# A change to a kernel

A Trainium2 kernel in Tile for eight cores. Each change is traced through the code before it is run; then its result is given, and at the end why.

## The inputs

From the reference program:

~~~python
D_MODEL = 1024
BATCH = 1
SEQ = 1024
DEPTH = 1
GRID_W = 64
CTX_LEN = 256
DA_HEADS = 4
DA_HEAD_DIM = 64
DA_V_DIM = 2 * DA_HEAD_DIM
DA_WIDTH = DA_HEADS * DA_V_DIM
HG_HEADS = 4
HG_HEAD_DIM = 128
HG_WIDTH = HG_HEADS * HG_HEAD_DIM
MIX_WIDTH = DA_WIDTH + HG_WIDTH
IN_WIDTH = 3 * DA_WIDTH + 5 * HG_WIDTH
SPLITS = (DA_WIDTH, 2 * DA_WIDTH, 3 * DA_WIDTH, 3 * DA_WIDTH + HG_WIDTH,
          3 * DA_WIDTH + 2 * HG_WIDTH, 3 * DA_WIDTH + 3 * HG_WIDTH, 3 * DA_WIDTH + 4 * HG_WIDTH)
CTX_KV_END = 3 * DA_WIDTH + 3 * HG_WIDTH
CTX_SPLITS = (DA_WIDTH, 2 * DA_WIDTH, 2 * DA_WIDTH + HG_WIDTH, 2 * DA_WIDTH + 2 * HG_WIDTH)
CHUNK = 64
Q_BLOCK = 128
N_EXPERTS = 16
CAPACITY_FACTOR = 2
EXPERT_FF = 1024
ROPE_THETA = 10000.0
NORM_EPS = 1e-6
kernel_name = "hybrid_diffattn_hgrn2_ecmoe_dit_layer"
_drawn_inputs = setup_float32
def setup_float32(seed: int = 0) -> dict:
    key = jax.random.key(0)
    ks = jax.random.split(key, 24)
    D = D_MODEL
    def nrm(k, shape, scale):
        return jax.random.normal(k, shape, jnp.float32) * scale
    return {
        "x": nrm(ks[0], (BATCH, SEQ, D), 1.0),
        "c": nrm(ks[1], (BATCH, D), 1.0),
        "ctx": nrm(ks[2], (BATCH, CTX_LEN, D), 1.0),
        "c_ctx": nrm(ks[3], (D,), 1.0),
        "w_ada": nrm(ks[4], (DEPTH, D, 6 * D), 0.5 * D ** -0.5),
        "b_ada": nrm(ks[5], (DEPTH, 6 * D), 0.02),
        "norm_pre_mix": 1.0 + nrm(ks[6], (DEPTH, D), 0.05),
        "norm_post_mix": 1.0 + nrm(ks[7], (DEPTH, D), 0.05),
        "norm_pre_ffn": 1.0 + nrm(ks[8], (DEPTH, D), 0.05),
        "norm_post_ffn": 1.0 + nrm(ks[9], (DEPTH, D), 0.05),
        "w_in": nrm(ks[10], (DEPTH, D, IN_WIDTH), D ** -0.5),
        "da_lambda_q1": nrm(ks[11], (DEPTH, DA_HEAD_DIM), 0.1),
        "da_lambda_k1": nrm(ks[12], (DEPTH, DA_HEAD_DIM), 0.1),
        "da_lambda_q2": nrm(ks[13], (DEPTH, DA_HEAD_DIM), 0.1),
        "da_lambda_k2": nrm(ks[14], (DEPTH, DA_HEAD_DIM), 0.1),
        "da_subln": 1.0 + nrm(ks[15], (DEPTH, DA_V_DIM), 0.05),
        "hg_lower_bound": nrm(ks[16], (DEPTH + 1, 2, HG_WIDTH), 0.5),
        "hg_norm": 1.0 + nrm(ks[17], (DEPTH, HG_HEAD_DIM), 0.05),
        "w_out": nrm(ks[18], (DEPTH, MIX_WIDTH, D), MIX_WIDTH ** -0.5),
        "w_router": nrm(ks[19], (DEPTH, D, N_EXPERTS), D ** -0.5),
        "w_gate": nrm(ks[20], (DEPTH, N_EXPERTS, D, EXPERT_FF), D ** -0.5),
        "w_up": nrm(ks[21], (DEPTH, N_EXPERTS, D, EXPERT_FF), D ** -0.5),
        "w_down": nrm(ks[22], (DEPTH, N_EXPERTS, EXPERT_FF, D), EXPERT_FF ** -0.5),
    }
def setup_float32(seed=0):
    import zlib
    import numpy as np
    out = dict(_drawn_inputs(seed))
    spreads = {}
    factors = {'norm_post_ffn': 3.816,
     'da_lambda_k1': 2.731,
     'da_lambda_q2': 3.598,
     'da_lambda_k2': 4.412,
     'da_subln': 2.896}
    for name, (base, spread) in spreads.items():
        noise = np.random.default_rng([zlib.crc32(name.encode()), seed]).standard_normal(out[name].shape)
        drawn = base * np.exp(spread * noise) if base else spread * noise
        out[name] = jnp.asarray(drawn.astype(out[name].dtype))
    for name, factor in factors.items():
        out[name] = (out[name] * factor).astype(out[name].dtype)
    return out
def setup_inputs():
    return {k: jnp.asarray(v).astype(jnp.bfloat16) for k, v in setup_float32(0).items()}
~~~

## The kernel

This version passes the check below. Parts that the changes do not touch are left out, as marked.

~~~python
import numpy as np
import ml_dtypes
from concourse import mybir
import concourse.bass as bass
from concourse.kernels.custom_comms.mesh import (
    tile_mesh_allgather_device,
    tile_mesh_alltoall_device,
)
dt = mybir.dt
Alu = mybir.AluOpType
AF = mybir.ActivationFunctionType
AX = mybir.AxisListType
F16, F32, BF = dt.float16, dt.float32, dt.bfloat16
RG = [list(range(8))]
# ... lines 15 to 22 left out
def _tables():
# ... lines 24 to 29 left out
    sgn = np.concatenate([-np.ones(16), np.ones(16), -np.ones(16), np.ones(16)])
    sin = sin * sgn[None]
    cs = np.stack([np.concatenate([cos, cos], 1).T, np.concatenate([sin, sin], 1).T], 1)
    rope = cs.astype(np.float16)
    c4 = cs.reshape(128, 2, 8, 2, 64)
    ropeq = np.stack([c4[:, :, :, d].reshape(128, 2, 512) for d in range(2)]).astype(np.float16)
    ident = np.eye(128)
# ... lines 37 to 47 left out
def kernel(tc, ins, outs):
    nc = tc.nc
    V, A, G, T = nc.vector, nc.scalar, nc.gpsimd, nc.tensor
    pid = nc.partition_id()
    hd = pid // 2
    dr = pid % 2
# ... lines 54 to 62 left out
    with ExitStack() as st:
        P = st.enter_context(tc.sbuf_pool(name="persist", bufs=1))
        W = st.enter_context(tc.sbuf_pool(name="wts", bufs=1, side="right"))
        phP = ExitStack()
        PS = phP.enter_context(tc.psum_pool(name="ps", bufs=2))
        def big(name, dtype=F32):
            n = 1536 if dtype == F32 else 3072
            return PS.tile([128, n], dtype, name=name, tag="big")
        def small(name, dtype=F32):
            n = 512 if dtype == F32 else 1024
            return PS.tile([128, n], dtype, name=name, tag="s")
# ... lines 74 to 81 left out
        id32 = P.tile([128, 128], F32, name="id32")
        idb = P.tile([128, 128], BF, name="idb")
        sgn = P.tile([128, 4], F32, name="sgn")
# ... lines 85 to 87 left out
        cols = P.tile([128, 84], F32, name="cols")
        ident, perm, tri, iot = (c16[:, i * 128 : (i + 1) * 128] for i in range(4))
# ... lines 90 to 97 left out
        phI = ExitStack()
# ... lines 99 to 104 left out
        xown = P.tile([128, 1024], BF, name="xown")
# ... lines 106 to 124 left out
        win = {}
        late = []
        def winload(n, off):
            win[n] = A0.tile([128, 8, 128], BF, name="w_" + n)
# ... lines 129 to 135 left out
        wr = P.tile([128, 8, 16], BF, name="wr")
        nc.sync.dma_start(out=wr[:], in_=ins["w_router"][0].rearrange("(k p) x -> p k x", p=128))
        def sigmoid_chain(dst, src, scale=-1.0):
            A.activation(dst, src, AF.Exp, scale=scale)
            V.tensor_scalar(out=dst, in0=dst, scalar1=1e18, scalar2=None, op0=Alu.min)
            A.activation(dst, dst, AF.Ln, bias=1.0)
            A.activation(dst, dst, AF.Exp, scale=-1.0)
        csg = X0.tile([128, 2], F32, name="csg")
        cs16 = A0.tile([128, 2], F16, name="cs16")
        sigmoid_chain(csg[:], cin[:])
        V.tensor_tensor(out=cs16[:], in0=csg[:], in1=cin[:], op=Alu.mult)
# ... lines 147 to 158 left out
        V.tensor_scalar(out=xro[:], in0=xown[:], scalar1=rx[:, 0:1], scalar2=None, op0=Alu.mult)
        V.tensor_scalar(out=xco[:], in0=xcown[:], scalar1=rx[0:32, 1:2], scalar2=None, op0=Alu.mult)
# ... lines 161 to 184 left out
        V.tensor_copy(out=cols[:], in_=pc[:, 0:84])
# ... lines 186 to 190 left out
        V.tensor_scalar(out=b1[:], in0=cols[:, 40:48], scalar1=1.0, scalar2=None, op0=Alu.add)
# ... lines 192 to 194 left out
        V.tensor_reduce(out=mA[:].rearrange("p a b -> p (a b)"), in_=recv32[0][:, :, 320:352].rearrange("p r x -> p x r"), axis=AX.X, op=Alu.add)
        bcc = lambda a: a.unsqueeze(1).to_broadcast([128, 2, 8])
        V.tensor_tensor(out=gs1[:], in0=mA[:, 8:16, :].rearrange("p k c -> p c k"), in1=bcc(b1[:]), op=Alu.add)
        V.tensor_tensor(out=gs1[:], in0=gs1[:], in1=bcc(cols[:, 0:8]), op=Alu.mult)
        V.tensor_tensor(out=sh1[:], in0=mA[:, 0:8, :].rearrange("p k c -> p c k"), in1=bcc(cols[:, 32:40]), op=Alu.add)
        hT = A0.tile([128, 8, 1280], F16, name="hT")
        ev = None
        for k in range(8):
            src = recv[k // 4][:, :, (k % 4) * 160 : (k % 4) * 160 + 160]
            dst = hT[:, k, 256:1280].rearrange("p (r t) -> p r t", t=128)
            V.tensor_scalar(
                out=hT[:, k, 0:256].rearrange("p (r t) -> p r t", t=32), in0=src[:, :, 128:160], scalar1=gs1[:, 1, k : k + 1],
                scalar2=sh1[:, 1, k : k + 1], op0=Alu.mult, op1=Alu.add,
            )
            if k % 2 == 0:
                i_ = V.tensor_scalar(
                    out=dst, in0=src[:, :, 0:128], scalar1=gs1[:, 0, k : k + 1], scalar2=sh1[:, 0, k : k + 1], op0=Alu.mult, op1=Alu.add,
                )
                ev, last_h = ev or i_, i_
            else:
                A.activation(dst, src[:, :, 0:128], AF.Identity, bias=sh1[:, 0, k : k + 1], scale=gs1[:, 0, k : k + 1])
        hTo = P.tile([128, 8, 128], F16, name="hTo")
        for k in range(8):
            G.tensor_scalar(
                out=hTo[:, k], in0=mine[k // 4][:, (k % 4) * 160 : (k % 4) * 160 + 128], scalar1=gs1[:, 0, k : k + 1], scalar2=sh1[:, 0, k : k + 1], op0=Alu.mult, op1=Alu.add,
            )
        late.append(winload("q", hd * 128))
        wvi = A0.tile([128, 8, 256], BF, name="wvi")
        late.append(nc.sync.dma_start(out=wvi[:, :, 0:128], in_=wv[:, :, bass.ds(hd * 128 + 1024, 128)]))
        late.append(nc.sync.dma_start(out=wvi[:, :, 128:256], in_=wv[:, :, bass.ds(hd * 128 + 2560, 128)]))
        rope = A0.tile([128, 2, 1024], F16, name="rope")
        late.append(nc.sync.dma_start(out=rope[:], in_=rope_d[:, :, :]))
        ropeq = A0.tile([128, 2, 512], F16, name="ropeq")
        late.append(nc.sync.dma_start(out=ropeq[:], in_=ropeq_d.rearrange("d p c t -> p d c t")[:, bass.ds(dr, 1)].rearrange("p d c t -> p (d c) t")))
        late.append(winload("hq", hd * 128 + 3072))
        wa2 = W.tile([128, 8192], BF, name="wa2", tag="w_gate0")
        late.append(nc.sync.dma_start(out=wa2[:, 0:4096], in_=ins["w_ada"][0, bass.ds(pid * 128, 128), 2048:6144]))
        wg_in = wa2[:, 4096:8192].rearrange("p (k x) -> p k x", k=8)
        late.append(nc.sync.dma_start(out=wg_in, in_=wv[:, :, 3584:4096]))
        def wload(pool, n, e_, tag=None):
            w_ = pool.tile([128, 8, 1024], BF, name=f"{n}{e_}", tag=tag or f"{n}{e_}")
            src = ins["w_out"][0] if n == "w_out" else ins[n][0, e_]
            src = src.rearrange("(k p) f -> p k f", p=128)
            for q_ in range(2):
                i_ = nc.sync.dma_start(out=w_[:, 4 * q_ : 4 * q_ + 4], in_=src[:, 4 * q_ : 4 * q_ + 4])
                late.append(i_)
            return w_
        wo = wload(W, "w_out", 0)
        for i_ in late:
            after(i_, ev)
        phX.close()
        SEG = ((0, 512), (512, 512), (1024, 256))
        H0 = phA.enter_context(tc.sbuf_pool(name="pH", bufs=1, reuse_waits="tile"))
        def mm(ps, w, lo, n, ks=range(8)):
            for k in ks:
                for o in range(0, n, 512):
                    w_ = min(512, n - o)
# ... lines 252 to 261 stand in the diff
        V.tensor_scalar(out=lbc[:, 0:1], in0=lbc[:, 0:1], scalar1=1e18, scalar2=1.0, op0=Alu.min, op1=Alu.add)
# ... lines 263 to 369 stand in the diff
                for i in range(4):
# ... lines 371 to 399 stand in the diff
        def S(i, sub):
            sps = aS[i, sub] = big("sps")
# ... lines 402 to 409 stand in the diff
            nm = aM[i, sub] = H0.tile([128, 1], F32, name="nm", tag="nm", bufs=3)
            V.tensor_scalar(out=nm[:], in0=mx[:], scalar1=-0.125, scalar2=None, op0=Alu.mult)
        def EX(i, sub):
            p16 = H0.tile([128, 1280], F16, name="p16", tag="p16", bufs=4)
            sm = H0.tile([128, 1], F32, name="sm", tag="sm", bufs=4)
            aP[i, sub] = p16, sm
            A.activation(p16[:], aS[i, sub][:, 0:1280], AF.Exp, bias=aM[i, sub][:, 0:1], scale=0.125, accum_out=sm[:])
        def SM(i, sub):
            sm = aP[i, sub][1]
            V.reciprocal(out=sm[:], in_=sm[:])
            if sub == 1:
                V.tensor_tensor(out=sm[:], in0=sm[:], in1=lam[:, 2:3], op=Alu.mult)
            d_ = aG[i, sub] = H0.tile([128, 128], F16, name="dg", tag="dg", bufs=4)
            V.tensor_scalar(out=d_[:], in0=ident, scalar1=sm[:, 0:1], scalar2=None, op0=Alu.mult)
        def AP(i, seg):
            if seg == 0:
                aT[i] = H0.tile([128, 1280], F16, name="aT", tag="aT", bufs=2)
            lo, n = SEG[seg]
            aps = small("aps")
# ... lines 429 to 444 stand in the diff
            pn = small("pn")
            T.matmul(pn[:], lhsT=ones16[:], rhs=osq_[:], start=True, stop=True)
            rn = H0.tile([128, 512], F32, name="rn")
            rsqrt(rn[:], pn[:], 1.0 / 128, rn[:])
            V.scalar_tensor_tensor(out=sda[:].rearrange("p a b -> p (a b)"), in0=oda[:], scalar=sub8[:, 0:1], in1=rn[:], op0=Alu.mult, op1=Alu.mult)
            tile_mesh_alltoall_device(tc, rda[:], sda[:], replica_groups=RG)
        pdf = pdS[:].rearrange("p a b c -> p (a b) c")
        nslot = [m + dr * (31 - 2 * m) for m in range(32)]
        at = lambda t_, m: t_[:, bass.ds(nslot[m], 1), :].rearrange("p a b -> p (a b)")
        ch_m = iter(range(31))
        def CH(n=1):
# ... lines 456 to 586 stand in the diff
                T.matmul(pO[:, i * 128 : i * 128 + 128], lhsT=vi[:, 2 + blk, 128:256], rhs=scT[:, blk * 128 : blk * 128 + 128], start=True, stop=False)
                for j in range(4):
# ... lines 589 to 595 stand in the diff
        inp = lambda k: rda[:, 2 * k : 2 * k + 2, :].rearrange("p a b -> p (a b)") if k < 4 else yin[:, (k - 4) * 128 : (k - 3) * 128]
        osum = Q0.tile([128, 512], F32, name="osum")
        yin = Q0.tile([128, 512], F16, name="yin")
        osq = Q0.tile([128, 512], BF, name="osq")
        rr = Q0.tile([128, 512], F32, name="rr", tag="t4", bufs=3)
        yps = big("yps")
        yT = big("yT")
        def ytok(ks):
            for k in ks:
                for g in range(2):
                    T.matmul(yps[:, g * 512 : g * 512 + 512], lhsT=inp(k), rhs=wo[:, k, g * 512 : g * 512 + 512], start=(k == 0), stop=(k == 7))
        def ychan(ks):
            for k in ks:
                for d in range(8):
                    T.matmul(yT[:, d * 128 : d * 128 + 128], lhsT=wo[:, k, d * 128 : d * 128 + 128], rhs=inp(k), start=False, stop=(k == 7 and d % 4 == 3))
        for g in range(2):
            T.matmul(yT[:, g * 512 : g * 512 + 512], lhsT=ident, rhs=zer[:], start=True, stop=False)
        wps = small("wps")
        for i in range(5):
            T.matmul(wps[:], lhsT=ident, rhs=shg[:, 0:4].rearrange("p a b -> p (a b)"), start=True, stop=True)
        ev = V.tensor_tensor(
            out=osum[:].rearrange("p (a b) -> p a b", a=4), in0=rhg[:, 0:8:2, :], in1=rhg[:, 1:8:2, :], op=Alu.add
        )
        A.activation(osq[:], osum[:], AF.Square)
        V.tensor_tensor(out=osum[:], in0=osum[:], in1=sg[:], op=Alu.mult)
        ytok(range(4))
        pss = small("pss")
# ... lines 623 to 625 left out
        V.tensor_tensor(out=yin[:], in0=rr[:], in1=osum[:], op=Alu.mult)
# ... lines 627 to 629 left out
        wt[("w_gate", 1)] = wload(Q0, "w_gate", 1)
        for i_ in late:
            after(i_, ev)
        st2 = Q0.tile([128, 8], F32, name="st2")
        yT32 = Q0.tile([128, 1024], F32, name="yT32", tag="t4", bufs=3)
        yb = Q0.tile([128, 1024], F32, name="yb", tag="t4", bufs=3)
        for g in range(2):
            c_, d_ = slice(g * 512, g * 512 + 512), slice(512 - g * 512, 1024 - g * 512)
            A.activation(junk[:, c_], yps[:, c_], AF.Square, accum_out=st2[:, g : g + 1])
            V.tensor_tensor(out=yb[:, d_], in0=yps[:, d_], in1=bc[0][:, d_], op=Alu.mult)
        V.tensor_tensor(out=st2[:, 0:1], in0=st2[:, 0:1], in1=st2[:, 1:2], op=Alu.add)
        rsqrt(st2[:, 1:2], st2[:, 0:1], 1.0 / 1024, st2[:, 2:3])
        x1 = Q0.tile([128, 1024], F32, name="x1")
        A.activation(yT32[:, 0:512], yT[:, 0:512], AF.Copy)
        A.activation(yT32[:, 512:1024], yT[:, 512:1024], AF.Copy)
        for g in range(2):
            c_ = slice(g * 512, g * 512 + 512)
            V.scalar_tensor_tensor(out=x1[:, c_], in0=yb[:, c_], scalar=st2[:, 1:2], in1=xown[:, c_], op0=Alu.mult, op1=Alu.add)
            A.activation(junk[:, c_], x1[:, c_], AF.Square, accum_out=st2[:, 3 + g : 4 + g])
        V.tensor_tensor(out=st2[:, 3:4], in0=st2[:, 3:4], in1=st2[:, 4:5], op=Alu.add)
# ... lines 650 to 654 left out
        V.scalar_tensor_tensor(out=lg[:], in0=ply[:, 0:16], scalar=st2[:, 1:2], in1=lgab[:, 0:16], op0=Alu.mult, op1=Alu.add)
        V.scalar_tensor_tensor(out=lg[:], in0=lg[:], scalar=st2[:, 5:6], in1=lgab[:, 16:32], op0=Alu.mult, op1=Alu.add)
        sm2 = Q0.tile([128, 4], F32, name="sm2")
        V.tensor_reduce(out=sm2[:, 0:1], in_=lg[:], axis=AX.X, op=Alu.max, negate=True)
# ... lines 659 to 662 left out
        V.reciprocal(out=sm2[:, 2:3], in_=sm2[:, 1:2])
# ... lines 664 to 677 left out
        V.tensor_scalar(out=naf[:], in0=afm[:], scalar1=-(1.0 + 2.0**-23), scalar2=-1e-37, op0=Alu.mult, op1=Alu.add)
# ... lines 679 to 715 left out
        V.tensor_tensor(out=sl[:].rearrange("p a b -> p (a b)"), in0=pp[:, 0:16], in1=mk[:].rearrange("p a b -> p (a b)"), op=Alu.mult)
        V.tensor_scalar(out=sl[:], in0=sl[:], scalar1=-1.0, scalar2=None, op0=Alu.add)
# ... lines 718 to 738 left out
        TQ = 32
# ... lines 740 to 746 left out
        def gate_up(e_, g):
            wg, wu, _ = wts(e_)
# ... lines 749 to 753 left out
            i_ = A.activation(sgm[:], pG[:, 0:512], AF.Silu)
            V.tensor_tensor(out=hid[e_][:, g * 512 : g * 512 + 512], in0=sgm[:], in1=pG[:, 512:1024], op=Alu.mult)
            return i_
        def turn(e_, small=small):
# ... lines 758 to 766 left out
        def down(e_, g):
# ... lines 768 to 771 left out
            o_ = yo[e_][:, g * 512 : g * 512 + 512]
# ... lines 773 to 777 left out
        def sc(q_, d2, on_act):
# ... lines 779 to 788 left out
            o_ = fs[:, :, d2 * 2 : d2 * 2 + 2].rearrange("p r d t -> p d r t")
            i_ = pf_[:].rearrange("p (d r t) -> p d r t", d=2, r=8)
# ... lines 791 to 799 left out
        def fin_a(q_):
# ... lines 801 to 806 left out
            src = pz[:, 0:256].rearrange("p (d t) -> p d t", t=TQ)
# ... lines 808 to 831 left out
        V.tensor_copy(out=afb[:], in_=afm[:])
# ... lines 833 to 836 left out
        V.tensor_copy(out=asl[:], in_=pa[:, 0:2])
# ... lines 838 to 843 left out
        PT = st.enter_context(tc.psum_pool(name="pt", bufs=8, reuse_waits="tile"))
        def tb(name, dtype=F32):
            return PT.tile([128, 512 if dtype == F32 else 1024], dtype, name=name, tag="b")
        with tc.manual_schedule(engines={mybir.EngineType.PE, mybir.EngineType.Activation, mybir.EngineType.DVE}):
# ... lines 848 to 876 left out
~~~

## The check

Each version is built for the chip and then run in the instruction-level simulator with its race detector on. The run must end, and the outputs must be finite and agree with the reference within bounds. A version can fail by a data race, a semaphore race, a deadlock, NaN or inf, wrong values, a read of memory that it has not written, or a refusal by the build. The simulator fills memory that was never written with NaN and refuses most reads of bytes that still belong to an earlier tile. Tile gives a tile its slot at its first write; tiles of one tag take their slots in the order in which the code first writes them, while other ready work may be reordered; a deadlock over slots is found when the kernel is built.

## Change 1, to the kernel above

~~~diff
--- before.py
+++ after.py
@@ -252,10 +252,12 @@
                     T.matmul(ps[:, o : o + w_], lhsT=w[:, k, :], rhs=hT[:, k, lo + o : lo + o + w_], start=(k == 0), stop=(k == 7))
         msk = H0.tile([128, 512], dt.uint16, name="msk")
         nc.gpsimd.dma_start(out=msk[:], in_=mask_d.rearrange("d p f -> p d f")[:, bass.ds(dr, 1), :].rearrange("p d f -> p (d f)"))
-        zps, kps = big("zps"), big("kps")
-        for ks in (range(4), range(4, 8)):
-            mm(zps, win["f"], 0, 1280, ks)
-            mm(kps, win["k"], 0, 1280, ks)
+        scT = H0.tile([128, 1024], F16, name="scT")
+        G.memset(scT[:], 0.0)
+        one32 = H0.tile([128, 128], F32, name="one32")
+        G.memset(one32[:], 1.0)
+        wr32 = H0.tile([128, 8, 16], F32, name="wr32")
+        G.tensor_copy(out=wr32[:], in_=wr[:])
         lbc = P.tile([128, 3], F32, name="lbc")
         V.tensor_tensor(out=lbc[:, 0:1], in0=cols[:, 83:84], in1=cols[:, 82:83], op=Alu.subtract)
         A.activation(lbc[:, 0:1], lbc[:, 0:1], AF.Exp)
@@ -263,107 +265,91 @@
         V.reciprocal(out=lbc[:, 0:1], in_=lbc[:, 0:1])
         V.tensor_scalar(out=lbc[:, 1:2], in0=lbc[:, 0:1], scalar1=-1.0, scalar2=1.0, op0=Alu.mult, op1=Alu.add)
         V.tensor_scalar(out=lbc[:, 2:3], in0=lbc[:, 0:1], scalar1=1.0, scalar2=-1.0, op0=Alu.mult, op1=Alu.add)
-        e = H0.tile([128, 1284], F32, name="e", tag="f32", bufs=3)[:, 0:1280]
-        sigmoid_chain(e[:], zps[:, 0:1280])
+        zps, kps = big("zps"), big("kps")
+        f32t = lambda name: H0.tile([128, 1284], F32, name=name, tag="f32", bufs=3)
         kT = H0.tile([128, 1280], F16, name="kT")
         kraw = H0.tile([128, 1024], F16, name="kraw", tag="kq")
-        A.activation(kraw[:], kps[:, 256:1280], AF.Copy)
-        V.tensor_copy(out=kT[:, 0:256], in_=kps[:, 0:256])
-        lf = H0.tile([128, 1284], F32, name="lf", tag="f32", bufs=3)[:, 0:1280]
-        A.activation(lf[:], e[:], AF.Ln, bias=lbc[:, 0:1], scale=lbc[:, 1:2])
+        qraw = H0.tile([128, 512], F16, name="qraw", tag="qo")
+        qT = H0.tile([128, 512], F16, name="qT")
         kk = H0.tile([128, 1280], F16, name="kk")
-        lfs = H0.tile([128, 1284], F32, name="lfs", tag="f32", bufs=3)
-        V.memset(lfs[:, 0:2], 0.0)
-        V.memset(lfs[:, 1282:1284], 0.0)
-        V.tensor_scalar(out=lfs[:, 2:1282], in0=lf[:], scalar1=-5.4, scalar2=sgn[:, 0:1], op0=Alu.max, op1=Alu.mult)
         zero = P.tile([128, 1], F32, name="zero")
         V.memset(zero[:], 0.0)
         E = H0.tile([128, 1282], F32, name="E")
-        V.tensor_tensor_scan(out=E[:], data0=lfs[:, bass.ds(1 - dr, 1282)], data1=zero[:, 0:1].to_broadcast([128, 1282]), initial=0.0, op0=Alu.add, op1=Alu.add)
-        G.tensor_scalar(out=kk[:], in0=e[:], scalar1=lbc[:, 2:3], scalar2=lbc[:, 1:2], op0=Alu.mult, op1=Alu.add)
-        qps = small("qps")
+        vi = H0.tile([128, 10, 256], F16, name="vi")
         hTq = hT[:, :, 256:1280].rearrange("p k (j t) -> p k j t", t=128)
-        for k in range(8):
-            T.matmul(qps[:, 0:512], lhsT=win["q"][:, k, :], rhs=hTq[:, k, :, bass.ds(dr * 64, 64)], start=(k == 0), stop=(k == 7))
-        qraw = H0.tile([128, 512], F16, name="qraw", tag="qo")
-        A.activation(qraw[:], qps[:, 0:512], AF.Copy)
-        def rope_apply(dst, raw, cs, sn):
+        r3 = lambda a: a.rearrange("p (n c) -> p n c", c=32)
+        El = r3(E[:, 257:1281])
+        ropes = {}
+        def rope_a(key, raw, cs, sn):
             pr = small("pr")
             T.matmul(pr[:], lhsT=perm, rhs=raw, start=True, stop=True)
             t1 = H0.tile([128, 512], F16, name="rt1", tag="rt1", bufs=2)
             t2 = H0.tile([128, 512], F16, name="rt2", tag="rt2", bufs=2)
+            G.tensor_tensor(out=t2[:], in0=raw, in1=cs, op=Alu.mult)
             V.tensor_tensor(out=t1[:], in0=pr[:], in1=sn, op=Alu.mult)
-            G.tensor_tensor(out=t2[:], in0=raw, in1=cs, op=Alu.mult)
+            ropes[key] = t1, t2
+        def rope_b(key, dst):
+            t1, t2 = ropes[key]
             V.tensor_tensor(out=dst, in0=t1[:], in1=t2[:], op=Alu.add)
-        qT = H0.tile([128, 512], F16, name="qT")
-        rope_apply(qT[:], qraw[:], ropeq[:, 0], ropeq[:, 1])
-        for i in range(2):
-            rope_apply(kT[:, 256 + 512 * i : 768 + 512 * i], kraw[:, 512 * i : 512 * i + 512], rope[:, 0, 512 * i : 512 * i + 512], rope[:, 1, 512 * i : 512 * i + 512])
-        pm2 = small("pm2")
-        for ch in range(16, 48):
-            T.matmul(pm2[:, ch - 16 : ch - 15], lhsT=wa2[:, (ch - 16) * 128 : (ch - 15) * 128], rhs=cs16[:, 0:1], start=True, stop=True)
+        pvt = {}
+        def PV(tt):
+            if tt % 2 == 0:
+                pvt[tt // 2] = small("pv")
+            pv = pvt[tt // 2]
+            o = (tt % 2) * 256
+            for k in range(8):
+                T.matmul(pv[:, o : o + 256], lhsT=hT[:, k, tt * 128 : tt * 128 + 128], rhs=wvi[:, k, :], start=(k == 0), stop=(k == 7))
+        def VE(t2):
+            A.activation(vi[:, t2 * 2 : t2 * 2 + 2, :].rearrange("p a b -> p (a b)"), pvt[t2][:], AF.Copy)
         modB = A0.tile([128, 32], F32, name="modB")
         modBall = A0.tile([128, 8, 32], F32, name="modBall")
-        V.tensor_copy(out=modB[:], in_=pm2[:, 0:32])
-        tile_mesh_allgather_device(tc, modBall[:], modB[:], "R p f -> S p R f", replica_groups=RG)
         mB = P.tile([128, 32], F32, name="mB")
-        V.tensor_reduce(out=mB[:], in_=modBall[:].rearrange("p r x -> p x r"), axis=AX.X, op=Alu.add)
-        V.tensor_tensor(out=mB[:], in0=mB[:], in1=cols[:, 48:80], op=Alu.add)
-        vi = H0.tile([128, 10, 256], F16, name="vi")
-        for g5 in range(2):
-            pv = big("pv")
-            for i in range(5):
+        sg = P.tile([128, 512], F16, name="sg")
+        pgs = H0.tile([128, 512], F32, name="pgs")
+        def MODB():
+            pm2 = small("pm2")
+            for ch in range(16, 48):
+                T.matmul(pm2[:, ch - 16 : ch - 15], lhsT=wa2[:, (ch - 16) * 128 : (ch - 15) * 128], rhs=cs16[:, 0:1], start=True, stop=True)
+            V.tensor_copy(out=modB[:], in_=pm2[:, 0:32])
+            tile_mesh_allgather_device(tc, modBall[:], modB[:], "R p f -> S p R f", replica_groups=RG)
+        def MODSUM():
+            V.tensor_reduce(out=mB[:], in_=modBall[:].rearrange("p r x -> p x r"), axis=AX.X, op=Alu.add)
+            V.tensor_tensor(out=mB[:], in0=mB[:], in1=cols[:, 48:80], op=Alu.add)
+        def PG():
+            pg = small("pg")
+            for h in range(4):
                 for k in range(8):
-                    tt = g5 * 5 + i
-                    T.matmul(pv[:, i * 256 : i * 256 + 256], lhsT=hT[:, k, tt * 128 : tt * 128 + 128], rhs=wvi[:, k, :], start=(k == 0), stop=(k == 7))
-            A.activation(vi[:, g5 * 5 : g5 * 5 + 5, :].rearrange("p a b -> p (a b)"), pv[:, 0:1280], AF.Copy)
-        sg = P.tile([128, 512], F16, name="sg")
-        pg = small("pg")
-        for h in range(4):
-            for k in range(8):
-                T.matmul(pg[:, h * 128 : h * 128 + 128], lhsT=wg_in[:, k, h * 128 : h * 128 + 128], rhs=hTo[:, k, :], start=(k == 0), stop=(k == 7))
-        pgs = H0.tile([128, 512], F32, name="pgs")
-        A.activation(pgs[:], pg[:], AF.Copy)
-        r3 = lambda a: a.rearrange("p (n c) -> p n c", c=32)
-        El = r3(E[:, 257:1281])
+                    T.matmul(pg[:, h * 128 : h * 128 + 128], lhsT=wg_in[:, k, h * 128 : h * 128 + 128], rhs=hTo[:, k, :], start=(k == 0), stop=(k == 7))
+            A.activation(pgs[:], pg[:], AF.Copy)
         prv = H0.tile([128, 32], F32, name="prv")
         end = H0.tile([128, 32], F32, name="end")
         ectx = H0.tile([128, 1], F32, name="ectx")
         gch = H0.tile([128, 32], F32, name="gch")
+        gct = H0.tile([128, 32], F32, name="gct")
         kw = H0.tile([128, 1280], F16, name="kw")
-        V.tensor_copy(out=prv[:], in_=E[:, bass.ds(dr * 33 + 256, 993)][:, 0:993:32])
-        V.tensor_copy(out=end[:], in_=E[:, bass.ds(288 - dr * 31, 993)][:, 0:993:32])
-        V.tensor_copy(out=ectx[:], in_=E[:, bass.ds(256 - dr * 255, 1)])
-        x32 = H0.tile([128, 1284], F32, name="x32", tag="f32", bufs=3)[:, 0:1024]
         xw = H0.tile([128, 1280], F16, name="xw", tag="xw", bufs=2)
-        A.activation(xw[:, 0:256], E[:, 1:257], AF.Exp, bias=ectx[:, 0:1], scale=-1.0)
-        V.tensor_tensor(out=r3(x32[:]), in0=end[:].unsqueeze(2).to_broadcast([128, 32, 32]), in1=El, op=Alu.subtract)
-        A.activation(xw[:, 256:1280], x32[:], AF.Exp)
-        V.tensor_tensor(out=kw[:], in0=kk[:], in1=xw[:], op=Alu.mult)
-        V.tensor_tensor(out=gch[:], in0=end[:], in1=prv[:], op=Alu.subtract)
-        A.activation(gch[:], gch[:], AF.Exp)
-        gct = H0.tile([128, 32], F32, name="gct")
-        V.tensor_scalar(out=gct[:], in0=gch[:, ::-1], scalar1=sgn[:, 1:2], scalar2=None, op0=Alu.mult)
-        V.scalar_tensor_tensor(out=gct[:], in0=gch[:], scalar=sgn[:, 2:3], in1=gct[:], op0=Alu.mult, op1=Alu.add)
         kTok = H0.tile([128, 10, 128], F16, name="kTok")
-        for g in range(2):
-            pk = small("pk", F16)
+        hq = H0.tile([128, 1024], F16, name="hq")
+        Sall = H0.tile([128, 32, 128], F16, name="Sall")
+        pdS = H0.tile([128, 8, 4, 128], F16, name="pdS")
+        pkt = {}
+        def PK(g):
+            pk = pkt[g] = small("pk", F16)
             for i in range(5):
                 T.transpose(pk[:, i * 128 : i * 128 + 128], kw[:, (g * 5 + i) * 128 : (g * 5 + i) * 128 + 128], ident)
-            V.tensor_copy(out=kTok[:, g * 5 : g * 5 + 5, :].rearrange("p a b -> p (a b)"), in_=pk[:, 0:640])
-        hq = H0.tile([128, 1024], F16, name="hq")
+        def KTOK(g):
+            V.tensor_copy(out=kTok[:, g * 5 : g * 5 + 5, :].rearrange("p a b -> p (a b)"), in_=pkt[g][:, 0:640])
         def HQ(g):
             hqps = small("hqps")
             mm(hqps, win["hq"], 256 + 512 * g, 512)
             A.activation(hq[:, g * 512 : g * 512 + 512], hqps[:], AF.Copy)
-        HQ(0)
-        Sall = H0.tile([128, 32, 128], F16, name="Sall")
-        ps0 = small("ps0")
-        for i in range(2):
-            T.matmul(ps0[:, 0:128], lhsT=kTok[:, i, :], rhs=vi[:, i, 128:256], start=(i == 0), stop=(i == 1))
-        V.tensor_copy(out=Sall[:, bass.ds(31 * dr, 1), :].rearrange("p a b -> p (a b)"), in_=ps0[:, 0:128])
-        pdS = H0.tile([128, 8, 4, 128], F16, name="pdS")
-        for g in range(2):
+        def S0():
+            ps0 = small("ps0")
+            for i in range(2):
+                T.matmul(ps0[:, 0:128], lhsT=kTok[:, i, :], rhs=vi[:, i, 128:256], start=(i == 0), stop=(i == 1))
+            V.tensor_copy(out=Sall[:, bass.ds(31 * dr, 1), :].rearrange("p a b -> p (a b)"), in_=ps0[:, 0:128])
+        pdt = {}
+        def PD(g):
             pdb = big("pdb")
             pds = small("pds")
             for j in range(4):
@@ -371,29 +357,26 @@
                     r0, tt = 32 * j, 2 + g * 4 + i
                     o_ = pdb[:, j * 512 + i * 128 : j * 512 + i * 128 + 128] if j < 3 else pds[:, i * 128 : i * 128 + 128]
                     T.matmul(o_, lhsT=kTok[r0 : r0 + 32, tt, :], rhs=vi[r0 : r0 + 32, tt, 128:256], start=True, stop=True, tile_position=(r0, 0))
-            big_o, big_i = pdS[:, g * 4 : g * 4 + 4, 0:3, :].rearrange("p a j b -> p j a b"), pdb[:].rearrange("p (j a b) -> p j a b", j=3, b=128)
-            sm_o, sm_i = pdS[:, g * 4 : g * 4 + 4, 3, :], pds[:].rearrange("p (a b) -> p a b", b=128)
-            if g == 0:
-                A.activation(big_o, big_i, AF.Copy)
-                V.tensor_copy(out=sm_o, in_=sm_i)
+            pdt[g] = (
+                (pdS[:, g * 4 : g * 4 + 4, 0:3, :].rearrange("p a j b -> p j a b"), pdb[:].rearrange("p (j a b) -> p j a b", j=3, b=128)),
+                (pdS[:, g * 4 : g * 4 + 4, 3, :], pds[:].rearrange("p (a b) -> p a b", b=128)),
+            )
+        def PDE(g, part, on_act):
+            o_, i_ = pdt[g][part]
+            if on_act:
+                A.activation(o_, i_, AF.Copy)
             else:
-                V.tensor_copy(out=big_o, in_=big_i)
-                A.activation(sm_o, sm_i, AF.Copy)
-        HQ(1)
+                V.tensor_copy(out=o_, in_=i_)
+        lam = P.tile([128, 4], F32, name="lam")
+        lt = P.tile([128, 2, 64], F32, name="lt")
+        sub8 = P.tile([128, 1], F32, name="sub8")
         with tc.issue_after(last_h.ins):
-            lam = P.tile([128, 4], F32, name="lam")
-            lt = P.tile([128, 2, 64], F32, name="lt")
             V.tensor_tensor(out=lt[:], in0=lamr[:, 0:4:2, :], in1=lamr[:, 1:4:2, :], op=Alu.mult)
             V.tensor_reduce(out=lam[:, 0:2], in_=lt[:], axis=AX.X, op=Alu.add)
             A.activation(lam[:, 0:2], lam[:, 0:2], AF.Exp)
             V.tensor_tensor(out=lam[:, 2:3], in0=lam[:, 1:2], in1=lam[:, 0:1], op=Alu.subtract)
             V.tensor_scalar(out=lam[:, 2:3], in0=lam[:, 2:3], scalar1=-0.2, scalar2=None, op0=Alu.add)
-            sub8 = P.tile([128, 1], F32, name="sub8")
             V.tensor_scalar(out=sub8[:], in0=cols[:, 80:81], scalar1=0.8, scalar2=None, op0=Alu.mult)
-        phI.close()
-        W2 = st.enter_context(tc.sbuf_pool(name="wts2", bufs=1, side="right", reuse_waits="tile"))
-        wt = {("w_up", 0): wload(W2, "w_up", 0)}
-        wt[("w_down", 0)] = wload(W2, "w_down", 0)
         sda = P.tile([128, 8, 64], F16, name="sda")
         rda = P.tile([128, 8, 64], F16, name="rda")
         aS, aM, aP, aG, aT = {}, {}, {}, {}, {}
@@ -402,8 +385,6 @@
             r0 = 64 * sub
             for lo, n in SEG:
                 T.matmul(sps[:, lo : lo + n], lhsT=qT[r0 : r0 + 64, i * 128 : i * 128 + 128], rhs=kT[r0 : r0 + 64, lo : lo + n], start=True, stop=True)
-            for _ in range(3):
-                T.matmul(sps[:, 1280:1536], lhsT=ident, rhs=kT[:, 0:256], start=True, stop=True)
         def MX(i, sub):
             mx = H0.tile([128, 1], F32, name="mx", tag="mx", bufs=3)
             V.tensor_reduce(out=mx[:], in_=aS[i, sub][:, 0:1280], axis=AX.X, op=Alu.max)
@@ -429,16 +410,13 @@
             for o in range(0, n, 128):
                 for sub in range(2):
                     T.matmul(aps[:, o : o + 128], lhsT=aP[i, sub][0][:, lo + o : lo + o + 128], rhs=aG[i, sub][:], start=(sub == 0), stop=(sub == 1))
-            if seg == 1:
-                V.tensor_copy(out=aT[i][:, lo : lo + n], in_=aps[:, 0:n])
-            else:
-                A.activation(aT[i][:, lo : lo + n], aps[:, 0:n], AF.Copy)
+            A.activation(aT[i][:, lo : lo + n], aps[:, 0:n], AF.Copy)
+        oda = H0.tile([128, 512], F16, name="oda", tag="qo")
         def AV(i):
             po = small("po")
             for kt in range(10):
                 T.matmul(po[:, 0:128], lhsT=vi[:, kt, 0:128], rhs=aT[i][:, kt * 128 : kt * 128 + 128], start=(kt == 0), stop=(kt == 9))
             A.activation(oda[:, i * 128 : i * 128 + 128], po[:, 0:128], AF.Copy)
-        oda = H0.tile([128, 512], F16, name="oda", tag="qo")
         def attend_end():
             osq_ = H0.tile([128, 512], BF, name="osq_")
             A.activation(osq_[:], oda[:], AF.Square)
@@ -456,131 +434,96 @@
             for m in [m_ for _, m_ in zip(range(n), ch_m)]:
                 V.scalar_tensor_tensor(out=at(Sall, m + 1), in0=at(Sall, m), scalar=gct[:, m : m + 1], in1=at(pdf, m), op0=Alu.mult, op1=Alu.add)
         qx = H0.tile([128, 1024], F16, name="qx", tag="kq")
-        x32b = H0.tile([128, 1284], F32, name="x32", tag="f32", bufs=3)[:, 0:1024]
-        G.tensor_tensor(out=r3(x32b[:]), in0=El, in1=prv[:].unsqueeze(2).to_broadcast([128, 32, 32]), op=Alu.subtract)
-        xq = H0.tile([128, 1280], F16, name="xw", tag="xw", bufs=2)
-        A.activation(xq[:, 0:1024], x32b[:], AF.Exp)
-        G.tensor_tensor(out=qx[:], in0=hq[:], in1=xq[:, 0:1024], op=Alu.mult)
-        x32c = H0.tile([128, 1284], F32, name="x32", tag="f32", bufs=3)[:, 0:1024]
-        G.tensor_tensor(out=r3(x32c[:]), in0=El, in1=El[:, :, 16:17].to_broadcast([128, 32, 32]), op=Alu.subtract)
         ep = H0.tile([128, 1024], BF, name="ep")
         en = H0.tile([128, 1024], BF, name="en")
+        xs = {}
+        def XQ0():
+            xs["q"] = f32t("x32")[:, 0:1024]
+            G.tensor_tensor(out=r3(xs["q"]), in0=El, in1=prv[:].unsqueeze(2).to_broadcast([128, 32, 32]), op=Alu.subtract)
+        def XC0():
+            xs["c"] = f32t("x32")[:, 0:1024]
+            G.tensor_tensor(out=r3(xs["c"]), in0=El, in1=El[:, :, 16:17].to_broadcast([128, 32, 32]), op=Alu.subtract)
+        def XQ1():
+            xq = H0.tile([128, 1280], F16, name="xw", tag="xw", bufs=2)
+            A.activation(xq[:, 0:1024], xs["q"], AF.Exp)
+            xs["xq"] = xq
+        def XQ2():
+            G.tensor_tensor(out=qx[:], in0=hq[:], in1=xs["xq"][:, 0:1024], op=Alu.mult)
         def EPN(sgn_):
-            t32 = H0.tile([128, 1284], F32, name="ep32" if sgn_ > 0 else "en32", tag="f32", bufs=3)[:, 0:1024]
-            A.activation(t32[:], x32c[:], AF.Exp, scale=sgn_)
+            t32 = f32t("ep32" if sgn_ > 0 else "en32")[:, 0:1024]
+            A.activation(t32, xs["c"], AF.Exp, scale=sgn_)
             if sgn_ > 0:
-                G.tensor_tensor(out=ep[:], in0=hq[:], in1=t32[:], op=Alu.mult)
+                G.tensor_tensor(out=ep[:], in0=hq[:], in1=t32, op=Alu.mult)
             else:
-                G.tensor_tensor(out=en[:], in0=kk[:, 256:1280], in1=t32[:], op=Alu.mult)
-        with tc.manual_schedule(engines={mybir.EngineType.PE, mybir.EngineType.Activation, mybir.EngineType.DVE}):
-            S(0, 0)
-            S(0, 1)
-            MX(0, 0)
-            CH()
-            EX(0, 0)
-            MX(0, 1)
-            CH()
-            S(1, 0)
-            SM(0, 0)
-            EPN(1.0)
-            EX(0, 1)
-            S(1, 1)
-            MX(1, 0)
-            SM(0, 1)
-            CH()
-            EX(1, 0)
-            for i in range(4):
-                AP(i, 0)
-                if i < 3:
-                    MX(i + 1, 1)
-                    CH()
-                AP(i, 1)
-                AP(i, 2)
-                if i < 3:
-                    EX(i + 1, 1)
-                    if i == 0:
-                        EPN(-1.0)
-                    SM(i + 1, 0)
-                    CH()
-                if i < 2:
-                    S(i + 2, 0)
-                AV(i)
-                if i < 2:
-                    S(i + 2, 1)
-                    MX(i + 2, 0)
-                    EX(i + 2, 0)
-                if i < 3:
-                    SM(i + 1, 1)
-                    CH(2)
-            CH(31)
-        wt[("w_gate", 0)] = wload(W, "w_gate", 0)
+                G.tensor_tensor(out=en[:], in0=kk[:, 256:1280], in1=t32, op=Alu.mult)
         vec = P.tile([128, 4, 8], F32, name="vec")
-        G.tensor_tensor(out=vec[:, 0], in0=mB[:, 0:8], in1=cols[:, 8:16], op=Alu.mult)
-        G.tensor_scalar(out=vec[:, 1], in0=mB[:, 16:24], scalar1=1.0, scalar2=None, op0=Alu.add)
-        G.tensor_tensor(out=vec[:, 1], in0=vec[:, 1], in1=cols[:, 16:24], op=Alu.mult)
-        G.tensor_copy(out=vec[:, 2], in_=mB[:, 8:16])
-        G.tensor_tensor(out=vec[:, 3], in0=mB[:, 24:32], in1=cols[:, 24:32], op=Alu.mult)
         bc = [P.tile([128, 1024], F32 if i == 0 else F16, name=f"bc{i}") for i in range(3)]
-        pvr = small("pvr")
-        T.transpose(pvr[0:32, 0:128], vec[:].rearrange("p a b -> p (a b)"), id32[:])
-        vr32 = H0.tile([32, 128], F32, name="vr32")
-        vr16 = H0.tile([32, 128], F16, name="vr16")
-        V.tensor_copy(out=vr32[:], in_=pvr[0:32, 0:128])
-        V.tensor_copy(out=vr16[:], in_=pvr[0:32, 0:128])
-        DP = st.enter_context(tc.tile_pool(name="rows_d", bufs=1, space=bass.MemoryType.DRAM))
-        d32 = DP.tile([8, 128], F32, name="d32")
-        d16 = DP.tile([32, 128], F16, name="d16")
-        nc.gpsimd.dma_start(out=d32[:, :], in_=vr32[0:8, :])
-        nc.gpsimd.dma_start(out=d16[:, :], in_=vr16[:, :])
-        for i in range(3):
-            src = d32[:, :] if i == 0 else d16[8 * i : 8 * i + 8, :]
-            nc.sync.dma_start(out=bc[i][:], in_=src.rearrange("a b -> (a b)").unsqueeze(0).to_broadcast([128, 1024]))
-        wr32 = H0.tile([128, 8, 16], F32, name="wr32")
-        G.tensor_copy(out=wr32[:], in_=wr[:])
         wr1 = H0.tile([128, 8, 16], F32, name="wr1")
         wrx = H0.tile([128, 8, 16], F32, name="wrx")
         wr3 = H0.tile([128, 8, 3, 16], BF, name="wr3")
-        G.tensor_tensor(out=wr1[:], in0=wr32[:], in1=vec[:, 1].unsqueeze(2).to_broadcast([128, 8, 16]), op=Alu.mult)
         wr2 = P.tile([128, 8, 16], F32, name="wr2")
-        G.tensor_tensor(out=wr2[:], in0=wr1[:], in1=vec[:, 0].unsqueeze(2).to_broadcast([128, 8, 16]), op=Alu.mult)
         wsh = H0.tile([128, 8, 16], F32, name="wsh")
-        G.tensor_tensor(out=wsh[:], in0=wr32[:], in1=vec[:, 2].unsqueeze(2).to_broadcast([128, 8, 16]), op=Alu.mult)
         wsr = H0.tile([128, 16], F32, name="wsr")
-        V.tensor_reduce(out=wsr[:], in_=wsh[:].rearrange("p k x -> p x k"), axis=AX.X, op=Alu.add)
-        one32 = H0.tile([128, 128], F32, name="one32")
-        G.memset(one32[:], 1.0)
-        G.tensor_copy(out=wr3[:, :, 0], in_=wr1[:])
-        G.tensor_tensor(out=wrx[:], in0=wr1[:], in1=wr3[:, :, 0], op=Alu.subtract)
-        G.tensor_copy(out=wr3[:, :, 1], in_=wrx[:])
-        G.tensor_tensor(out=wrx[:], in0=wrx[:], in1=wr3[:, :, 1], op=Alu.subtract)
-        G.tensor_copy(out=wr3[:, :, 2], in_=wrx[:])
-        scT = H0.tile([128, 1024], F16, name="scT")
-        G.memset(scT[:], 0.0)
-        for g in range(2):
+        def VEC():
+            G.tensor_tensor(out=vec[:, 0], in0=mB[:, 0:8], in1=cols[:, 8:16], op=Alu.mult)
+            G.tensor_scalar(out=vec[:, 1], in0=mB[:, 16:24], scalar1=1.0, scalar2=None, op0=Alu.add)
+            G.tensor_tensor(out=vec[:, 1], in0=vec[:, 1], in1=cols[:, 16:24], op=Alu.mult)
+            G.tensor_copy(out=vec[:, 2], in_=mB[:, 8:16])
+            G.tensor_tensor(out=vec[:, 3], in0=mB[:, 24:32], in1=cols[:, 24:32], op=Alu.mult)
+            G.tensor_tensor(out=wr1[:], in0=wr32[:], in1=vec[:, 1].unsqueeze(2).to_broadcast([128, 8, 16]), op=Alu.mult)
+            G.tensor_tensor(out=wr2[:], in0=wr1[:], in1=vec[:, 0].unsqueeze(2).to_broadcast([128, 8, 16]), op=Alu.mult)
+            G.tensor_tensor(out=wsh[:], in0=wr32[:], in1=vec[:, 2].unsqueeze(2).to_broadcast([128, 8, 16]), op=Alu.mult)
+            G.tensor_copy(out=wr3[:, :, 0], in_=wr1[:])
+            G.tensor_tensor(out=wrx[:], in0=wr1[:], in1=wr3[:, :, 0], op=Alu.subtract)
+            G.tensor_copy(out=wr3[:, :, 1], in_=wrx[:])
+            G.tensor_tensor(out=wrx[:], in0=wrx[:], in1=wr3[:, :, 1], op=Alu.subtract)
+            G.tensor_copy(out=wr3[:, :, 2], in_=wrx[:])
+        def ROWS():
+            pvr = small("pvr")
+            T.transpose(pvr[0:32, 0:128], vec[:].rearrange("p a b -> p (a b)"), id32[:])
+            vr32 = H0.tile([32, 128], F32, name="vr32")
+            vr16 = H0.tile([32, 128], F16, name="vr16")
+            V.tensor_copy(out=vr32[:], in_=pvr[0:32, 0:128])
+            V.tensor_copy(out=vr16[:], in_=pvr[0:32, 0:128])
+            DP = st.enter_context(tc.tile_pool(name="rows_d", bufs=1, space=bass.MemoryType.DRAM))
+            d32 = DP.tile([8, 128], F32, name="d32")
+            d16 = DP.tile([32, 128], F16, name="d16")
+            nc.sync.dma_start(out=d32[:, :], in_=vr32[0:8, :])
+            nc.sync.dma_start(out=d16[:, :], in_=vr16[:, :])
+            for i in range(3):
+                src = d32[:, :] if i == 0 else d16[8 * i : 8 * i + 8, :]
+                nc.sync.dma_start(out=bc[i][:], in_=src.rearrange("a b -> (a b)").unsqueeze(0).to_broadcast([128, 1024]))
+        lgab = P.tile([128, 32], F32, name="lgab")
+        def LGAB():
+            V.tensor_reduce(out=wsr[:], in_=wsh[:].rearrange("p k x -> p x k"), axis=AX.X, op=Alu.add)
+            xoT = H0.tile([128, 1024], BF, name="xoT", tag="xoT")
+            pxo = small("pxo", BF)
+            for k in range(8):
+                T.transpose(pxo[:, k * 128 : k * 128 + 128], xown[:, k * 128 : k * 128 + 128], idb[:])
+            A.activation(xoT[:], pxo[:], AF.Copy)
+            plg = xs["plg"] = small("plg")
+            for k in range(8):
+                T.matmul(plg[:, 0:48], lhsT=xoT[:, k * 128 : k * 128 + 128], rhs=wr3[:, k].rearrange("p a b -> p (a b)"), start=(k == 0), stop=(k == 7))
+            T.matmul(plg[:, 64:80], lhsT=one32[:], rhs=wsr[:], start=True, stop=True)
+            V.tensor_reduce(out=lgab[:, 0:16], in_=plg[:, 0:48].rearrange("p (a b) -> p b a", a=3), axis=AX.X, op=Alu.add)
+            V.tensor_copy(out=lgab[:, 16:32], in_=plg[:, 64:80])
+        def PQ(g):
             pq = small("pq")
             for i in range(4):
                 b = (g * 4 + i) * 128
                 T.matmul(pq[:, i * 128 : i * 128 + 128], lhsT=en[:, b : b + 128], rhs=ep[:, b : b + 128], start=True, stop=True)
             V.copy_predicated(out=scT[:, g * 512 : g * 512 + 512], mask=msk[:], data=pq[:])
-        xoT = H0.tile([128, 1024], BF, name="xoT", tag="xoT")
-        pxo = small("pxo", BF)
-        for k in range(8):
-            T.transpose(pxo[:, k * 128 : k * 128 + 128], xown[:, k * 128 : k * 128 + 128], idb[:])
-        A.activation(xoT[:], pxo[:], AF.Copy)
-        plg = small("plg")
-        for k in range(8):
-            T.matmul(plg[:, 0:48], lhsT=xoT[:, k * 128 : k * 128 + 128], rhs=wr3[:, k].rearrange("p a b -> p (a b)"), start=(k == 0), stop=(k == 7))
-        T.matmul(plg[:, 64:80], lhsT=one32[:], rhs=wsr[:], start=True, stop=True)
-        lgab = P.tile([128, 32], F32, name="lgab")
-        V.tensor_reduce(out=lgab[:, 0:16], in_=plg[:, 0:48].rearrange("p (a b) -> p b a", a=3), axis=AX.X, op=Alu.add)
-        V.tensor_copy(out=lgab[:, 16:32], in_=plg[:, 64:80])
-        attend_end()
         sgt = H0.tile([128, 512], F32, name="sgt")
-        sigmoid_chain(sgt[:], pgs[:])
-        V.scalar_tensor_tensor(out=sg[:], in0=sgt[:], scalar=cols[:, 81:82], in1=pgs[:], op0=Alu.mult, op1=Alu.mult)
+        def GATE():
+            A.activation(sgt[:], pgs[:], AF.Exp, scale=-1.0)
+            G.tensor_scalar(out=sgt[:], in0=sgt[:], scalar1=1e18, scalar2=None, op0=Alu.min)
+            A.activation(sgt[:], sgt[:], AF.Ln, bias=1.0)
+            A.activation(sgt[:], sgt[:], AF.Exp, scale=-1.0)
+            G.tensor_scalar(out=pgs[:], in0=pgs[:], scalar1=cols[:, 81:82], scalar2=None, op0=Alu.mult)
+            G.tensor_tensor(out=sg[:], in0=sgt[:], in1=pgs[:], op=Alu.mult)
         shg = P.tile([128, 8, 128], F16, name="shg")
         rhg = P.tile([128, 8, 128], F16, name="rhg")
-        for g in range(2):
+        def PO(g):
             pO = small("pO")
             for i in range(4):
                 blk = g * 4 + i
@@ -589,7 +532,152 @@
                     c_ = i * 128 + j * 32
                     T.matmul(pO[:, c_ : c_ + 32], lhsT=Sall[:, blk * 4 + j, :], rhs=qx[:, blk * 128 + j * 32 : blk * 128 + j * 32 + 32], start=False, stop=(j == 3))
             (V.tensor_copy if g else (lambda out, in_: A.activation(out, in_, AF.Copy)))(out=shg[:, g * 4 : g * 4 + 4].rearrange("p a b -> p (a b)"), in_=pO[:])
-        tile_mesh_alltoall_device(tc, rhg[:], shg[:], replica_groups=RG, stream=1)
+        with tc.manual_schedule(engines={mybir.EngineType.PE, mybir.EngineType.Activation, mybir.EngineType.DVE}):
+            mm(zps, win["f"], 0, 1280, range(4))
+            mm(kps, win["k"], 0, 1280, range(4))
+            mm(zps, win["f"], 0, 1280, range(4, 8))
+            qps = small("qps")
+            for k in range(8):
+                T.matmul(qps[:, 0:512], lhsT=win["q"][:, k, :], rhs=hTq[:, k, :, bass.ds(dr * 64, 64)], start=(k == 0), stop=(k == 7))
+            mm(kps, win["k"], 0, 1280, range(4, 8))
+            e = f32t("e")[:, 0:1280]
+            A.activation(e, zps[:, 0:1280], AF.Exp, scale=-1.0)
+            V.tensor_scalar(out=e, in0=e, scalar1=1e18, scalar2=None, op0=Alu.min)
+            A.activation(qraw[:], qps[:, 0:512], AF.Copy)
+            A.activation(e, e, AF.Ln, bias=1.0)
+            rope_a("q", qraw[:], ropeq[:, 0], ropeq[:, 1])
+            rope_b("q", qT[:])
+            PV(0)
+            A.activation(e, e, AF.Exp, scale=-1.0)
+            for i in range(2):
+                A.activation(kraw[:, i * 512 : i * 512 + 512], kps[:, 256 + i * 512 : 768 + i * 512], AF.Copy)
+            V.tensor_copy(out=kT[:, 0:256], in_=kps[:, 0:256])
+            lf = f32t("lf")[:, 0:1280]
+            A.activation(lf, e, AF.Ln, bias=lbc[:, 0:1], scale=lbc[:, 1:2])
+            for i in range(2):
+                rope_a(i, kraw[:, 512 * i : 512 * i + 512], rope[:, 0, 512 * i : 512 * i + 512], rope[:, 1, 512 * i : 512 * i + 512])
+            for i in range(2):
+                rope_b(i, kT[:, 256 + 512 * i : 768 + 512 * i])
+            G.tensor_scalar(out=kk[:], in0=e, scalar1=lbc[:, 2:3], scalar2=lbc[:, 1:2], op0=Alu.mult, op1=Alu.add)
+            lfs = f32t("lfs")
+            V.memset(lfs[:, 0:2], 0.0)
+            V.memset(lfs[:, 1282:1284], 0.0)
+            V.tensor_scalar(out=lfs[:, 2:1282], in0=lf, scalar1=-5.4, scalar2=sgn[:, 0:1], op0=Alu.max, op1=Alu.mult)
+            PV(1)
+            VE(0)
+            MODB()
+            S(0, 0)
+            S(0, 1)
+            V.tensor_tensor_scan(out=E[:], data0=lfs[:, bass.ds(1 - dr, 1282)], data1=zero[:, 0:1].to_broadcast([128, 1282]), initial=0.0, op0=Alu.add, op1=Alu.add)
+            PV(2)
+            PV(3)
+            VE(1)
+            V.tensor_copy(out=prv[:], in_=E[:, bass.ds(dr * 33 + 256, 993)][:, 0:993:32])
+            V.tensor_copy(out=end[:], in_=E[:, bass.ds(288 - dr * 31, 993)][:, 0:993:32])
+            V.tensor_copy(out=ectx[:], in_=E[:, bass.ds(256 - dr * 255, 1)])
+            x32 = f32t("x32")[:, 0:1024]
+            V.tensor_tensor(out=r3(x32), in0=end[:].unsqueeze(2).to_broadcast([128, 32, 32]), in1=El, op=Alu.subtract)
+            PV(4)
+            PV(5)
+            VE(2)
+            A.activation(xw[:, 0:256], E[:, 1:257], AF.Exp, bias=ectx[:, 0:1], scale=-1.0)
+            MX(0, 0)
+            A.activation(xw[:, 256:1280], x32, AF.Exp)
+            EX(0, 0)
+            V.tensor_tensor(out=kw[:], in0=kk[:], in1=xw[:], op=Alu.mult)
+            MX(0, 1)
+            PG()
+            V.tensor_tensor(out=gch[:], in0=end[:], in1=prv[:], op=Alu.subtract)
+            XQ0()
+            PK(0)
+            PK(1)
+            KTOK(0)
+            KTOK(1)
+            EX(0, 1)
+            A.activation(gch[:], gch[:], AF.Exp)
+            SM(0, 0)
+            S(1, 0)
+            PV(6)
+            PV(7)
+            VE(3)
+            MODSUM()
+            XC0()
+            XQ1()
+            VEC()
+            MX(1, 0)
+            SM(0, 1)
+            PV(8)
+            PV(9)
+            VE(4)
+            V.tensor_scalar(out=gct[:], in0=gch[:, ::-1], scalar1=sgn[:, 1:2], scalar2=None, op0=Alu.mult)
+            V.scalar_tensor_tensor(out=gct[:], in0=gch[:], scalar=sgn[:, 2:3], in1=gct[:], op0=Alu.mult, op1=Alu.add)
+            S0()
+            PD(0)
+            EX(1, 0)
+            PDE(0, 0, True)
+            PDE(0, 1, False)
+            HQ(0)
+            PD(1)
+            PDE(1, 1, True)
+            PDE(1, 0, False)
+            HQ(1)
+            EPN(1.0)
+            XQ2()
+            CH()
+            AP(0, 0)
+            S(1, 1)
+            MX(1, 1)
+            AP(0, 1)
+            AP(0, 2)
+            EX(1, 1)
+            CH()
+            S(2, 0)
+            EPN(-1.0)
+            AV(0)
+            SM(1, 0)
+            MX(2, 0)
+            CH(2)
+            EX(2, 0)
+            SM(1, 1)
+            ROWS()
+            for i in range(1, 4):
+                if i < 3:
+                    S(i + 1, 1)
+                AP(i, 0)
+                if i < 3:
+                    MX(i + 1, 1)
+                CH(2)
+                AP(i, 1)
+                AP(i, 2)
+                if i < 3:
+                    EX(i + 1, 1)
+                    SM(i + 1, 0)
+                if i == 1:
+                    S(3, 0)
+                    MX(3, 0)
+                CH(2)
+                AV(i)
+                if i == 1:
+                    EX(3, 0)
+                    PQ(0)
+                    PQ(1)
+                if i < 3:
+                    SM(i + 1, 1)
+                CH(2)
+                if i == 2:
+                    LGAB()
+                    GATE()
+            attend_end()
+            CH(31)
+            PO(0)
+            PO(1)
+            tile_mesh_alltoall_device(tc, rhg[:], shg[:], replica_groups=RG, stream=1)
+        phI.close()
+        W2 = st.enter_context(tc.sbuf_pool(name="wts2", bufs=1, side="right", reuse_waits="tile"))
+        wt = {}
+        wt[("w_gate", 0)] = wload(W, "w_gate", 0)
+        wt[("w_up", 0)] = wload(W2, "w_up", 0)
+        wt[("w_down", 0)] = wload(W2, "w_down", 0)
         phA.close()
         Q0 = st.enter_context(tc.sbuf_pool(name="pB", bufs=1, reuse_waits="tile"))
         wts = lambda e_: [wt[(n, e_)] for n in ("w_gate", "w_up", "w_down")]
~~~

### Trace

1. The hunks in order.
 - Hunk 1 (252): removes the `zps`/`kps` matmuls; moves up the Pool writes of `scT`, `one32`, `wr32`.
 - Hunk 2 (263): turns inline code into functions (`rope_a/b`, `PV`, `VE`, `MODB`, `MODSUM`, `PG`, `PK`, `KTOK`, `S0`, `PD`). `pv` moves from tag "big" to tag "s", two token tiles per bank.
 - Hunk 3 (371): `PDE` takes over the `pdS` evacuation; `lam` is computed earlier; `phI.close()`, `W2` and the weight loads leave this place.
 - Hunk 4 (402): the filler matmuls into `sps[:, 1280:1536]` go.
 - Hunk 5 (429): `AP` always evacuates on ScalarE; the `oda` declaration moves.
 - Hunk 6 (456): `XQ*`, `XC0`, `EPN`, `VEC`, `ROWS` (row DMAs now on `nc.sync`), `LGAB`, `PQ`, `GATE` (two ops move to Pool), `PO`.
 - Hunk 7 (589): one manual order for PE, ScalarE and VectorE; then `phI.close()`, `W2` and the loads.

2. Early "s" slots; there are two, A and B. `qps` takes A, `pr` for q takes B. `PV(0)` opens `pvt[0]`, which needs A after the `qraw` copy; that copy precedes the `Ln` on ScalarE and waits for nothing later. `pr` for 0 takes B after `t1` of q. Then `pr` for 1 comes while `pvt[0]` is still open, because `PV(1)` and `VE(0)` come later. Is that a cycle? With strict rotation `pr` 1 would be given A, and PE would wait for a `VE(0)` that needs the later `PV(1)`. But slots are allocated from a free pool: B is freed by `V.tensor_tensor(out=t1[:], in0=pr[:], ...)` of trip 0, which waits for nothing behind `pr` 1. So `pr` 1 gets B, `PV(1)` completes A, and `pm2` takes B. This is the tightest place in the "s" tag, and it closes on the free pool.

3. Remaining "s" tiles. `pvt[1]` and `pvt[2]` are each closed by their `VE` before the next pair is needed. `pg` is evacuated inside `PG()`. `PK(0)` and `PK(1)` take both slots and are freed by `KTOK(0)`, `KTOK(1)`; VectorE reaches those after `kw`, `MX(0, 1)` and the `gch` subtract, all with inputs issued earlier. Then come `pvt[3]`, `pvt[4]`, `ps0`, `pds`, `hqps`, `pds`, `hqps`, `aps` and so on, each with its reader placed before the tile two places on. `PDE(0, 1, False)` is on VectorE after `S0`, and `PDE(1, 1, True)` on ScalarE before the `HQ(1)` copy. No cycle.

4. "big" slots X and Y. `zps` is freed by the first `Exp`; `kps` by the `kraw` and `kT` copies. `S(0, 0)` and `S(0, 1)` take them. `S(1, 0)` takes the one freed by `EX(0, 0)`; `pdb` 0 the one freed by `EX(0, 1)`, earlier on ScalarE. `pdb` 1 needs `EX(1, 0)` or `PDE(0, 0, True)`, adjacent on ScalarE, and `EX(1, 0)` needs only `MX(1, 0)`. `S(1, 1)` takes the other. `S(2, 0)` needs `PDE(1, 0, False)` or `EX(1, 1)`, and `S(2, 1)` the other. At i = 1, `S(3, 0)` follows `EX(2, 0)`; at i = 2, `S(3, 1)` follows `EX(2, 1)` and `EX(3, 0)`. Each release is reachable.

5. SBUF tags.
 - `f32`, three buffers: `e`, `lf`, `lfs`, then `x32`, q, c, then `ep32`, `en32`. `e` ends at `kk`, `lf` at the `lfs` op, `lfs` at the scan. While c stays live, `ep32` takes what `x32` frees at `xw[:, 256:1280]` or what q frees at `XQ1`, and `en32` another. Closed.
 - `p16`, four: the fifth, `EX(2, 0)`, follows `AP(0, 2)`. The seventh, `EX(3, 0)`, follows `AP(1, 2)`. The eighth, `EX(3, 1)`, follows `AP(2, 2)`.
 - `dg`, four: the fifth, `SM(2, 0)`, follows `AP(1, 2)`; `sm` entries end at their `SM`. `mx`/`nm`, three: each `EX` follows its `MX` closely.
 - `rt1`, `rt2`, two: trip 1 reuses the buffers of q, which `rope_b("q", qT[:])` released before.
 - `qo` and `kq`, one each: `qraw` then `oda`, `kraw` then `qx`, with the rope readers long issued.

6. PSUM accumulation. In `PV`, the odd token tile's `start=(k == 0)` clears bits of the bank that holds the even half. By the Trainium skill (PSUM), only bits are cleared, not data, and the even group already had `k == 7`. `VE` therefore reads both 256-column halves intact. `zps` and `kps` split k into 0–3 and 4–7 with other banks between; their second halves have start False and no other start hits those banks. `PD` keeps each row tile j in its own bank (`pdb` banks 0–2 and `pds`).

7. Are the removed columns read? `MX` and `EX` both use `aS[i, sub][:, 0:1280]`; the matmuls write 512 + 512 + 256 = 1280. `PDE` reads all 1536 of `pdb`, written by j = 0..2 with four 128-column blocks each. No unwritten read.

8. Values before reads.
 - `vi`: `S0` needs tiles 0–1, `PD` 2–9, and all five `VE` precede `S0`. `kTok` comes from both `KTOK`.
 - `CH` needs `gct`, `Sall` and all of `pdS`; the first `CH()` follows both `PDE(1, ...)`. Counts: 1 + 1 + 2 before the loop, six per trip for three trips, 22 in all; `CH(31)` does the remaining 9 of 31.
 - Loop: at i = 1, `AP(1, 0)` needs `SM(1, 0)` and `SM(1, 1)`, both before. At i = 2, `SM(2, 0)` and `SM(2, 1)` came in trip 1. At i = 3, `SM(3, 0)` and `SM(3, 1)` came in trip 2.
 - `PQ` needs `ep`, `en`, `msk` and the zeroed `scT`: `EPN(-1.0)` precedes the loop, the memset is at the top.
 - `ROWS` and `LGAB` need `vec`, `wr3`, `wsh`: `VEC()` follows `MODSUM()`. `wr3` and `wsr` have all their writers.

9. Pool operands. `GATE` uses `sgt`, `pgs`, `cols`, `sg`, all SBUF; `kk`, `t2`, `XQ2`, `VEC` also read only SBUF. Does the in-place `pgs` multiply damage the `Exp`? The `Exp` reads `pgs` earlier in code, and Tile orders write after read. The product sgt·(pgs·cols) equals the old one up to rounding. Legal and right.

10. Row DMAs on `nc.sync`: `vr32` to `d32` is F32 to F32, `vr16` to `d16` F16 to F16, `bc[i]` likewise. The Trainium skill (DMA) ties casting to the GpSimd queue; nothing casts here. The read of `d32` after its write goes through a tracked DRAM tile, not through queue order.

11. Does VectorE block at `MODSUM()` in a cross-core cycle? The all-gather needs each core's `modB`, copied in `MODB()` well before, from `wa2` and `cs16` alone. Nothing there waits for another core's later step. The collectives keep their order: all-gather, all-to-all, all-to-all on stream 1. Their bodies are left out.

12. Memory lifetimes. `A0` now lives until after the schedule; `W2` opens after `phI.close()` with `reuse_waits="tile"`, as the region is released. `H0` has the same tiles; no new space. `wa2` shares tag `w_gate0` with the later `w_gate` load, which follows `MODB` and `PG` in code. `wt = {}` precedes its three entries, and `wts` follows. Whether `late` is emptied lies in left-out lines 627–629, the same for both versions; the load calls before them append just as they did.

13. Weighing. No step leaves a fault. The riskiest access is the second k-rope `pr` while `pvt[0]` is open; it closes on `t1` of trip 0 freeing B. A small doubt stays over the collectives inside the manual order. The forecast is a pass.

Verdict before the run: it passes the check (chance of passing: 80 in 100).

### Result

The version passed the check.

## Why change 1 passed

A near version read memory that it had not written, or went out of bounds:

~~~text
concourse.bass_interp.WorkerFailure: Worker process crashed during simulation: 1 (exit code 1), 8 (exit code 1)
Worker 1 raised RuntimeError: Attempt to read data for sbuf tensor hq_353 (id: 76) accessed memory that's potentially conflicting with
- recv1_187 (line 163, id: 36)
(The other workers' errors are in this exception's `raised`, and on stderr.)
~~~

From that version to this one:

~~~diff
--- before.py
+++ after.py
@@ -447,5 +447,7 @@
             xq = H0.tile([128, 1280], F16, name="xw", tag="xw", bufs=2)
             A.activation(xq[:, 0:1024], xs["q"], AF.Exp)
-            G.tensor_tensor(out=qx[:], in0=hq[:], in1=xq[:, 0:1024], op=Alu.mult)
+            xs["xq"] = xq
+        def XQ2():
+            G.tensor_tensor(out=qx[:], in0=hq[:], in1=xs["xq"][:, 0:1024], op=Alu.mult)
         def EPN(sgn_):
             t32 = f32t("ep32" if sgn_ > 0 else "en32")[:, 0:1024]
@@ -621,4 +623,5 @@
             HQ(1)
             EPN(1.0)
+            XQ2()
             CH()
             AP(0, 0)
~~~

The place where the near version broke is the product that reads `hq` on Pool. `hq` is filled only by `HQ(0)` and `HQ(1)`, far down the manual order, while `XQ1()` stands much earlier, just after `XC0()`. In the near version the multiply stood inside `XQ1`: `G.tensor_tensor(out=qx[:], in0=hq[:], in1=xq[:, 0:1024], op=Alu.mult)`. Issued there, it precedes every write of `hq`. Tile derives order from accesses already issued, so no wait on the later ScalarE copies could be made. The read met bytes that `hq` had not written; the message reports `hq_353` conflicting with `recv1_187`, an earlier tile whose bytes lay there.

In the passing version `XQ1` keeps only the `Exp` and saves `xs["xq"] = xq`. `XQ2()` stands after `HQ(1)` and `EPN(1.0)`, so both 512-column halves of `hq` have been written in issue order, and Tile makes Pool wait for them. The other reader, `ep` in `EPN(1.0)`, also follows `HQ(1)`. `qx` is first read in `PO(0)`, later still.

The deciding rule comes from the code and the message: with functions called from one schedule, the call order, not the definition order, decides whether a read has a writer.

On a chip. No chip run of this version is shown, and a pass in the simulator leaves that open.

The trace in hindsight. The forecast was right, but the trace missed the access at which the near version failed. Step 8 lists values before reads without naming `hq` for `XQ2` or `EPN(1.0)`, or `qx` for `PO`; step 9 checks `XQ2` only for memory legality. Step 13's "The riskiest access is the second k-rope `pr`" is false as a ranking: the near run failed at the `hq` read.

Recounted and holding: `CH` 4 + 18 = 22, leaving 9 of 31; the written score columns, 1280; `pdb`, 1536.

Step 2's free-pool release rested on an assumption about the builder, and step 11 on collective bodies left out; the pass settles both for the simulator, as it does the doubt over collectives inside the manual order.

To carry over. When inline code becomes functions called from one fixed schedule, list for each call every buffer it reads and find that buffer's writing calls earlier in the schedule, Pool operands included.
